# A change to a kernel

A Trainium2 kernel in raw Bass. Each change is traced through the code before it is run; then its result is given, and at the end why.

## The inputs

From the reference program:

~~~python
D_MODEL = 2048
BATCH = 1
SEQ = 256
DEPTH = 1
DEC_BATCH = 1
DEC_SEQ = 32
PAST_LEN = 256
CHUNK = 64
Q_BLOCK = 128
MIX_WIDTH = D_MODEL
W_ATTN = MIX_WIDTH // 2
W_SSM = MIX_WIDTH - W_ATTN
HEAD_DIM = 128
N_HEADS = W_ATTN // HEAD_DIM
SSM_GROUP = 16
N_SSM_GROUPS = W_SSM // SSM_GROUP
SSM_STATE = 64
N_EXPERT_GROUPS = 4
EXPERTS_PER_GROUP = 8
N_EXPERTS = N_EXPERT_GROUPS * EXPERTS_PER_GROUP
TOP_K = 2
D_EXPERT = D_MODEL // 4
MOE_BLOCK = 128
PLE_DIM = 256
ALPHA = (2 * DEPTH) ** 0.25
BETA = (8 * DEPTH) ** -0.25
LN_EPS = 1e-5
kernel_name = 'hymba_sb_s5_hmoe_stream_step'
~~~

The reference program's inputs, by name, type and shape:

~~~text
x_prompt: float32 [1, 256, 2048]
x_sample: float32 [1, 32, 2048]
p_prompt: float32 [1, 1, 256, 256]
p_sample: float32 [1, 1, 32, 256]
cache_k: float32 [1, 1, 256, 8, 128]
cache_v: float32 [1, 1, 256, 8, 128]
state_ssm_re: float32 [1, 1, 64, 64]
state_ssm_im: float32 [1, 1, 64, 64]
ln_in_g: float32 [2048]
ln_in_b: float32 [2048]
w_in: float32 [1, 2048, 4096]
ssm_lam_re: float32 [1, 64, 64]
ssm_lam_im: float32 [1, 64, 64]
ssm_log_step: float32 [1, 64]
ssm_b_re: float32 [1, 64, 64, 16]
ssm_b_im: float32 [1, 64, 64, 16]
ssm_c_re: float32 [1, 64, 16, 64]
ssm_c_im: float32 [1, 64, 16, 64]
ssm_d: float32 [1, 64, 16]
ssm_w_glu: float32 [1, 1024, 1024]
ssm_b_glu: float32 [1, 1024]
g_attn: float32 [1, 1024]
g_ssm: float32 [1, 1024]
w_out: float32 [1, 2048, 2048]
ln1_g: float32 [1, 2048]
ln1_b: float32 [1, 2048]
w_router_group: float32 [1, 2048, 4]
b_router_group: float32 [1, 4]
w_router_expert: float32 [1, 2048, 32]
b_router_expert: float32 [1, 32]
w_exp_gate: float32 [1, 32, 2048, 512]
w_exp_up: float32 [1, 32, 2048, 512]
w_exp_down: float32 [1, 32, 512, 2048]
w_ple_gate: float32 [1, 2048, 2048]
w_ple_proj: float32 [1, 256, 2048]
ln2_g: float32 [1, 2048]
ln2_b: float32 [1, 2048]
~~~

## The kernel

This version passes the check below. Parts that the changes do not touch are left out, as marked.

~~~python
import math
from contextlib import ExitStack
import concourse.bass as bass
from concourse import mybir
P = 128
POOL_PER_PAIR = 84
DVE_PER_CHUNK = 47
F32 = mybir.dt.float32
I32 = mybir.dt.int32
ALU = mybir.AluOpType
ACT = mybir.ActivationFunctionType
AX_X = mybir.AxisListType.X
ds = bass.ds
class OwnOrder:
    def __init__(self, eng, sem):
        self.eng, self.sem, self.base, self.n = eng, sem, 0, 0
# ... lines 17 to 19 left out
    def wait(self):
        self.eng.wait_ge(self.sem, self.base + self.n)
    def enter(self, base):
        self.base, self.n = base, 0
def build(nc, x_prompt, x_sample, p_prompt, p_sample, cache_k, cache_v, state_ssm_re, state_ssm_im,
# ... lines 25 to 30 left out
    _, TP, D = x_prompt.shape
    TS = x_sample.shape[1]
    T = TP + TS
    KC = D // P
# ... lines 35 to 37 left out
    NCH = W // P
# ... lines 39 to 42 left out
    NE, _, FE = w_exp_gate.shape[1:]
# ... lines 44 to 46 left out
    PLC = w_ple_proj.shape[1] // P
    LN_EPS = 1e-5
    ALPHA = 2.0 ** 0.25
    SCALE = float(DH) ** -0.5
    NEG = -1e30
    TT = [(0, P), (P, P), (2 * P, TS)]
    NT = len(TT)
    IN_ORDER = (2, 0, 1)
    assert (TP, TS, PAST, DH, JC, P // NS) == (256, 32, 256, P, 4, 2)
# ... lines 56 to 64 stand in the diff
    p_src = [p_prompt[0, 0, 0:P, :], p_prompt[0, 0, P:2 * P, :], p_sample[0, 0]]
    w_in_v = w_in[0].rearrange("(k p) n -> p k n", p=P)
# ... lines 67 to 82 left out
    RUN = D // 2 // P
    wg_v, wu_v = (w[0].rearrange("e (h p c) f -> p e h c f", h=2, c=RUN) for w in (w_exp_gate, w_exp_up))
# ... lines 85 to 95 stand in the diff
        nvec += n
    with ExitStack() as ctx:
        def sb(name, shape, dt=F32):
            return ctx.enter_context(nc.sbuf_tensor(name, shape, dt))
        def sem(name):
            return ctx.enter_context(nc.semaphore(name))
        bank = ctx.enter_context(nc.psum_tensor("bank", [P, 8, 512], F32))
        xT = sb("xT", [P, KC, T])
        accT = xT
        hT = sb("hT", [P, KC, T])
        mergedT = hT
        w_ring = sb("w_ring", [P, 4, D])
# ... lines 108 to 110 left out
        rows = sb("rows", [P, NT, D])
        DH2, FH = D // 2, FE // 2
        x_exp = rows[:, 0, 0:DH2]
        y_exp = rows[:, 1, 0:DH2]
        xT_exp = sb("xT_exp", [P, KC // 2, 2, B])
# ... lines 116 to 118 left out
        ident = sb("ident", [P, P])
        ones = sb("ones", [P, P])
        upper = sb("upper", [P, P])
# ... lines 122 to 127 stand in the diff
        w_router = sb("w_router", [P, KC, RW])
        b_router = sb("b_router", [P, RW])
        stats = sb("stats", [P, NT, 4, 6])
        mean_var = sb("mean_var", [P, NT, 2])
        var_eps = sb("var_eps", [P, NT])
# ... lines 133 to 140 left out
        SHARE = 3 * D // 8
        SIZE = NTAB + NOV + 1
        tab_f = sb("tab_f", [1, SIZE + NE + 2])
        tab = sb("tab", [1, SIZE + NE + 2], I32)
# ... lines 145 to 209 left out
        io = sb("io", [P, NE])
        route_at, rank_at, place_at = [0], [0], [0]
        def route(*shape):
            return carve(xT_exp[:].rearrange("p k h n -> p (k h n)"), shape, route_at)
        logits = route(NT, RW)
# ... lines 215 to 227 left out
        first_row = carve(hid_flat, (NE,), rank_at)
        more = carve(hid_flat, (NE,), rank_at)
        more_at = carve(hid_flat, (NE,), rank_at)
        jump = carve(sig_flat, (NE,), place_at)
        place = carve(sig_flat, (NT, NE), place_at)
        picked = carve(sig_flat, (NT, NE), place_at)
# ... lines 234 to 250 left out
        zeros_x = hT[:].rearrange("p k t -> p (k t)")[0:B, 2048:2048 + D]
# ... lines 252 to 256 left out
        router_landed = sem("router_landed")
# ... lines 258 to 261 left out
        pad_stored = sem("pad_stored")
# ... lines 263 to 272 left out
        pt_copied = sem("pt_copied")
# ... lines 274 to 279 left out
        w_landed = [sem(f"w_landed{s}") for s in range(4)]
        dense_done = sem("dense_done")
# ... lines 282 to 296 left out
        y_read = sem("y_read")
# ... lines 298 to 326 left out
        rms_ready = sem("rms_ready")
# ... lines 328 to 344 stand in the diff
        pick_ready = sem("pick_ready")
# ... lines 346 to 349 left out
        ew_landed = [sem(f"ew_landed{s}") for s in range(NEW)]
# ... lines 351 to 358 stand in the diff
        hidT_ready = sem("hidT_ready")
# ... lines 360 to 362 left out
        ye_stored = sem("ye_stored")
        plg_sig = sem("plg_sig")
# ... lines 365 to 381 left out
        N_GLU = 4 * NCH
        N_OUT = N_GLU + NCH
# ... lines 384 to 391 stand in the diff
            with eng.If(count > 0):
                with eng.Fori(0, NOV) as i:
# ... lines 394 to 401 stand in the diff
                                  ones[:, 0:2 * JC].rearrange("p (r j) -> p r j", r=2), ALU.mult))
# ... lines 403 to 418 left out
        def _(sp):
            def x_load(t):
                sp.dma_start(rows[0:TT[t][1], t, :], x_src[t]).then_inc(x_landed[t], 16)
# ... lines 422 to 433 left out
            def w_load(slot, wait, src, width=P):
                if wait is not None:
                    sp.wait_ge(dense_done, wait)
                    settled()
                sp.dma_start(w_ring[:, slot, 0:src.shape[1] * width].rearrange("p (k n) -> p k n", n=width),
                             src).then_inc(w_landed[slot], 16)
# ... lines 440 to 455 left out
            for t, (_, m) in enumerate(TT):
                sp.dma_start(p_rows[0:m, t, :], p_src[t]).then_inc(p_landed, 16)
            sp.dma_start(w_router[:, :, 0:NGRP], w_router_group[0].rearrange("(k p) n -> p k n", p=P)).then_inc(router_landed, 16)
# ... lines 459 to 464 stand in the diff
                w_load(s, N_GLU + s - 3, w_glu_v[:, :, 2 * s * P:2 * (s + 1) * P], 2 * P)
# ... lines 466 to 484 left out
            sp.wait_ge(pt_copied, PLC)
            for m in range(4, KC):
# ... lines 487 to 495 stand in the diff
                    settled()
                sp.dma_start(w_ring[:, slot, :].rearrange("p (k n) -> p k n", n=P), w_plg_v[:, :, ds(c * P, P)]).then_inc(w_landed[slot], 16)
                if proj_wait is not None:
# ... lines 499 to 509 stand in the diff
            sp.dma_start(w_ring[:, 2, :], ln2_g[0].partition_broadcast(P)).then_inc(gb2_landed, 16)
            ple_load(EARLY_PLE, 0, 0, N_PLE + 2 * EARLY_PLE - 1, N_PLE + 2 * EARLY_PLE)
# ... lines 512 to 519 left out
            def further(i):
# ... lines 521 to 528 left out
        def _(pool):
# ... lines 530 to 561 left out
            for n, t in enumerate(IN_ORDER):
                m = TT[t][1]
                pool.wait_ge(var_ready, n + 1)
                pool.tensor_tensor(rstd[0:m, t:t + 1], var_eps[0:m, t:t + 1], neg_half[0:m, :], ALU.pow).then_inc(rstd_ready, 1)
# ... lines 566 to 574 stand in the diff
                    pool.wait_ge(bcT_ready, c)
# ... lines 576 to 591 left out
                    return
# ... lines 593 to 623 stand in the diff
                                            rows[0:m, t, :], None).then_inc(rows_sorted, 16)
# ... lines 625 to 630 left out
            for t, (_, m) in enumerate(TT):
                pool.wait_ge(fin_var, t + 1)
                pool.tensor_tensor(rstd[0:m, t:t + 1], var_eps[0:m, t:t + 1], neg_half[0:m, :], ALU.pow).then_inc(fin_rstd, 1)
        @block.scalar
        def _(act):
            def copy(out, in_):
                return act.activation(out, in_, ACT.Copy)
# ... lines 638 to 643 left out
            copy(vecT[:], bank[:, 7, 0:nvec]).then_inc(vecT_copied, 1)
            act.wait_ge(vecT_copied, 1)
            for n, t in enumerate(IN_ORDER):
                m = TT[t][1]
                act.wait_ge(nm_ready, n + 1)
                act.activation(rows[0:m, t, :], rows[0:m, t, :], ACT.Identity, scale=rstd[0:m, t:t + 1],
                               bias=neg_mean[0:m, t:t + 1]).then_inc(xn_ready, 1)
            for k in range(0, KC, 2):
# ... lines 652 to 656 left out
                act.activation(xT[:, k, :], bank[:, k % 4, 0:T], ACT.Identity, scale=vecT[:, a:a + 1],
                               bias=vecT[:, b:b + 1]).then_inc(xt_even, 1)
# ... lines 659 to 734 left out
            act.wait_ge(pad_stored, PAD_STORES)
# ... lines 736 to 739 left out
            copy(last_rows[0:NJ], bank[0:NJ, 6, 0:4 * P].rearrange("p (f n) -> p f n", f=4)).then_inc(last_copied, 1)
# ... lines 741 to 748 left out
            act.activation(rms_s, rms_s, ACT.Sqrt).then_inc(rms_root, 1)
# ... lines 750 to 766 stand in the diff
                if further:
                    move(B)
# ... lines 769 to 777 left out
            def x_load(b, further=False):
                row = act.value_load(tab[0:1, ds(b, 1)], min_val=0, max_val=2 * T)
                def move(n):
                    for h in range(2):
# ... lines 782 to 798 stand in the diff
                act.wait_ge(ew_used, b * NEW + NEW)
                if not first:
                    act.wait_ge(ye_stored, b * 32)
                copy(y_exp[:, 0:512], bank[:, 3, :]).then_inc(ye_act, 1)
# ... lines 803 to 805 left out
            def ple_gate(c, bank_no=7, done=None):
                act.wait_ge(dense_done, done or c * 2 + (N_PLE + 1))
                if not (done and c == 0):
                    act.wait_ge(ple_mul, c)
                act.activation(ple_sig[:], bank[:, bank_no, 0:T], ACT.Sigmoid).then_inc(plg_sig, 1)
            def pair(i, first):
# ... lines 812 to 822 stand in the diff
                pair(i, False)
            with act.Fori(2 * PLE_PAIRS, NE) as b:
                expert(b, False)
            count = further_blocks(act, lambda i: expert(i + NE, False, further=True))
            act.wait_ge(ye_stored, count * 32 + NE * 32)
            act.wait_ge(xe_landed, count * 32 + (NE + 2) * 32)
            copy(all_stored_mark[:], zero_col[0:1, 0:1]).then_inc(all_stored, 1)
# ... lines 830 to 834 left out
        def _(pe):
            def dense(out, weights, moving, n):
                for k in range(n):
                    last_mm = pe.matmul(out, weights(k), moving[:, k, :], start=(k == 0), stop=(k == n - 1))
                return last_mm
            pe.wait_ge(ident_ready, 1)
            pe.wait_ge(vec_landed, 16 * len(vec_list))
            pe.transpose(bank[:, 7, 0:nvec], v_rows, ident[0:nvec, 0:nvec]).then_inc(vecT_ready, 1)
# ... lines 843 to 863 left out
            def bu(c, i, first):
                if not (first and i == 0):
                    pe.wait_ge(bu_used, c * JC + i)
                for r in range(2):
                    mm = pe.matmul(bank[:, 2 + r, 0:T], bcT[32 * i:32 * i + 32, r, :], uT[32 * i:32 * i + 32, :], start=True, stop=True)
                mm.then_inc(bu_ready, 1)
            def y_out(c, h):
                pe.wait_ge(h_ready, c * JC + 2 * h + 2)
                for r in range(2):
                    for i in (2 * h, 2 * h + 1):
                        mm = pe.matmul(bank[32 * i:32 * i + 32, 4, 0:T], bcT[:, 2 + r, 32 * i:32 * i + 32], h_ssm[:, i, r, :],
                                       start=(r == 0), stop=(r == 1))
                mm.then_inc(y_part, 1)
            def chunk(c, cur, prev, first):
# ... lines 878 to 927 left out
                if prev:
# ... lines 929 to 932 left out
                    for t, (t0, m) in enumerate(TT):
                        mm = pe.transpose(bank[0:m, 7, t * P:(t + 1) * P], vT[:, t0:t0 + m], ident[:])
# ... lines 935 to 943 stand in the diff
                    pe.transpose(bank[:, 5, P:2 * P], wgt[:, Z1:Z1 + P], ident[:])
                    pe.transpose(bank[:, 5, 2 * P:3 * P], wgt[:, Z1 + P:Z2], ident[:])
                    pe.transpose(bank[:, 5, 384:416], wgt[0:TS, Z2:Z2 + P], ident[0:TS, 0:TS])
                    pe.transpose(bank[:, 5, 416:448], wgt[0:TS, Z2 + P:Z2 + 2 * P], ident[0:TS, 0:TS])
# ... lines 948 to 953 stand in the diff
                if prev:
# ... lines 955 to 958 left out
                    for t in range(2):
                        pe.matmul(bank[:, 6, P:TP], v_nat[:, t, :], wT[:, (1 + t) * P:(2 + t) * P], start=(t == 0), stop=(t == 1))
# ... lines 961 to 968 stand in the diff
                chunk(c, True, True, False)
# ... lines 970 to 977 left out
            def glu_start(m):
# ... lines 979 to 982 left out
                pe.wait_ge(w_landed[m // 2], 16 * (NCH + 1))
                glu(m, 0, NCH - 1)
            def glu_rest(m):
                pe.wait_ge(z_done, NCH)
                if m >= GLU_AHEAD:
                    pe.wait_ge(w_landed[m // 2], 16 * (NCH + 1))
                if m >= 4:
                    pe.wait_ge(glu_sig, m - 3)
                glu(m, 0 if m >= GLU_AHEAD else NCH - 1, NCH).then_inc(dense_done, 1)
# ... lines 992 to 1000 left out
            pe.wait_ge(y_read, NCH)
            dense(bank[:, 4, 0:T], lambda k: ones[:], asq, NCH).then_inc(ass_ready, 1)
# ... lines 1003 to 1012 left out
            for m in range(NCH):
# ... lines 1014 to 1025 stand in the diff
                for s in range(4):
                    if k0 == 0:
                        pe.wait_ge(w_landed[s], 16 * (NCH + 2))
                    else:
                        pe.wait_ge(merged_s, NCH)
                    w = w_ring[:, s, :].rearrange("p (k n) -> p k n", n=P)
                    for k in range(k0, k1):
# ... lines 1033 to 1071 stand in the diff
            pe.matmul(bank[:, 1, NE:2 * NE], upper[:], pick[:, 1, :], start=False, stop=True)
            for out, lhs2, m in ((bank[0:TS, 1, 2 * NE:3 * NE], upper[0:TS, 0:TS], TS), (bank[:, 1, 3 * NE:4 * NE], ones[0:TS, :], P)):
# ... lines 1074 to 1077 left out
            def x_turn(b):
                pe.wait_ge(xe_landed, b * 32 + 32)
                for c in range(KC // 2):
                    mm = pe.transpose(bank[:, 1 + c // 4, (c % 4) * P:(c % 4 + 1) * P],
# ... lines 1082 to 1089 stand in the diff
                    w = e_ring[:, 2 * s:2 * s + 2, :].rearrange("p b (k f) -> p (b k) f", f=FE)
                    for c in range(RUN):
# ... lines 1092 to 1115 left out
            def ple_gate(c):
                pe.wait_ge(w_landed[0], c * 16 + 16 * (NCH + 3 + KC // 4 - EARLY_PLE))
                pe.wait_ge(ple_mul, c)
                w = w_ring[:, 0, :].rearrange("p (k n) -> p k n", n=P)
                dense(bank[:, 7, 0:T], lambda k: w[:, k, :], hT, KC).then_inc(dense_done, 1)
            def ple_proj(c):
                pe.wait_ge(w_landed[1], c * 16 + 16 * (NCH + 2 + KC // 4))
                pe.wait_ge(plg_sig, c + 1)
                w = w_ring[:, 1, 0:PLC * P].rearrange("p (k n) -> p k n", n=P)
                dense(bank[:, 7, 0:T], lambda k: w[:, k, :], pT, PLC).then_inc(dense_done, 1)
# ... lines 1126 to 1143 stand in the diff
            with pe.Fori(1, PLE_PAIRS) as i:
                pair(i, False)
            with pe.Fori(2 * PLE_PAIRS, NE) as b:
                expert(b, False)
            count = further_blocks(pe, lambda i: expert(i + NE, False))
            pe.wait_ge(ple_done, KC)
            pe.wait_ge(ye_act, count + NE)
            pe.wait_ge(ye_dve, count + NE)
            def acc_rows(t):
                t0, m = TT[t]
# ... lines 1154 to 1169 left out
        def _(dve):
# ... lines 1171 to 1179 left out
            def row_stats(t, m, src):
                for q in range(4):
                    own(dve.bn_stats(stats[0:m, t, q, :], src(q)))
                own.wait()
                own(dve.bn_aggr(mean_var[0:m, t, :], stats[0:m, t].rearrange("p q s -> p (q s)")))
                own.wait()
                return dve.tensor_scalar(var_eps[0:m, t:t + 1], mean_var[0:m, t, 1:2], LN_EPS, None, ALU.add)
            def neg_mean_of(t, m):
                return dve.scalar_tensor_tensor(out=neg_mean[0:m, t:t + 1], in0=mean_var[0:m, t, 0:1], scalar=-1.0,
                                                in1=rstd[0:m, t:t + 1], op0=ALU.mult, op1=ALU.mult)
# ... lines 1190 to 1300 left out
                    own(dve.tensor_copy(d_c, vecT[:, ds(c + vec_at["ssm_d"], 1)]))
# ... lines 1302 to 1353 left out
            dve.tensor_scalar(rms_a, bank[:, 4, 0:T], 1.0 / W, LN_EPS, ALU.mult, ALU.add).then_inc(ms_ready, 1)
# ... lines 1355 to 1358 left out
            dve.wait_ge(sss_ready, 1)
# ... lines 1360 to 1390 stand in the diff
            def iob(n):
                return io[:, 0:n].unsqueeze(1).to_broadcast([P, NT, n])
# ... lines 1393 to 1434 left out
            rank = counts[:, 0:3 * NE].rearrange("p (t e) -> p t e", t=NT)
            def over_tiles(v):
                return v.unsqueeze(1).to_broadcast([P, NT, NE])
# ... lines 1438 to 1444 left out
            own(dve.tensor_tensor_scan(more_at, more, zb, 0.0, ALU.add, ALU.add))
# ... lines 1446 to 1452 stand in the diff
                own(dve.tensor_tensor(picked, pk, place, ALU.mult))
                own.wait()
                own(dve.tensor_reduce(sums[:, k, :], picked, AX_X, ALU.add))
                own.wait()
# ... lines 1457 to 1467 stand in the diff
            dve.tensor_copy(idx[:, 2:4, :], sums[:, 2:4, :]).then_inc(idx_ready, 1)
            fr, mr, ma = first_row[0:1, :], more[0:1, :], more_at[0:1, :]
# ... lines 1470 to 1502 left out
            dve.tensor_copy(tab[:], tab_f[:]).then_inc(tab_ready, 1)
# ... lines 1504 to 1510 stand in the diff
                dve.wait_ge(gmul_ready, b + 1)
# ... lines 1512 to 1514 left out
                dve.tensor_copy(hidT[:].rearrange("p c h n -> p (c h n)"), bank[:, 5, 0:FC * B]).then_inc(hidT_copied, 1)
# ... lines 1516 to 1518 left out
                if not first:
                    dve.wait_ge(ye_stored, b * 32)
                dve.tensor_copy(y_exp[:, 512:DH2], bank[:, 4, :]).then_inc(ye_dve, 1)
            def ple(c, bank_no=7, done=None):
                dve.wait_ge(dense_done, done or c * 2 + (N_PLE + 2))
                dve.wait_ge(plg_sig, c + 1)
                if not (done and c == 0):
                    dve.wait_ge(ple_done, c)
                dve.tensor_tensor(ple_tmp[:], ple_sig[:], bank[:, bank_no, 0:T], ALU.mult).then_inc(ple_mul, 1)
                dve.wait_ge(ple_mul, c + 1)
                v, h = (u[:, ds(c, 1), :].rearrange("p a t -> p (a t)") for u in (accT, hT))
                dve.scalar_tensor_tensor(out=v, in0=h, scalar=ALPHA, in1=ple_tmp[:], op0=ALU.mult, op1=ALU.add).then_inc(ple_done, 1)
            def pair(i, first):
# ... lines 1532 to 1538 stand in the diff
                pair(i, False)
            with dve.Fori(2 * PLE_PAIRS, NE) as b:
                expert(b, False)
            further_blocks(dve, lambda i: expert(i + NE, False))
            for t, (_, m) in enumerate(TT):
                dve.tensor_scalar(gate1_diag[0:m, t, :], ident[0:m, :], gate1[0:m, t:t + 1], None, ALU.mult).then_inc(diag_ready, 1)
            dve.wait_ge(gb2_landed, 32)
            def fin_add(t):
# ... lines 1547 to 1549 left out
                b0 = 4 * (t % 2)
# ... lines 1551 to 1555 left out
                dve.tensor_scalar(neg_mean[0:m, t:t + 1], row_sum[0:m, t:t + 1], -1.0 / D, None, ALU.mult).then_inc(fin_nm, 1)
# ... lines 1557 to 1597 left out
~~~

## The check

Each version is built for the chip and then run in the instruction-level simulator with its race detector on. The run must end, and the outputs must be finite and agree with the reference within bounds. A version can fail by a data race, a semaphore race, a deadlock, NaN or inf, wrong values, a read of memory that it has not written, or a refusal by the build. The simulator fills memory that was never written with NaN and refuses most reads of bytes that still belong to an earlier tile.

## Change 1, to the kernel above

~~~diff
--- before.py
+++ after.py
@@ -56,9 +56,9 @@
     B = 64
     MB = -(-T // B)
     NOV = T * 2 // B
-    assert NOV % 3 == 0
+    assert NOV == 3 * (8 // 2 - 1)
     XROWS = 2 * T + B
-    YROWS = (NE + NOV) * B
+    YROWS = 2 * T + B + NOV * B
     RW = NGRP + NE
     x_src = [x_prompt[0, 0:P, :], x_prompt[0, P:2 * P, :], x_sample[0]]
     y_dst = [y_prompt[0, 0:P, :], y_prompt[0, P:2 * P, :], y_sample[0]]
@@ -85,11 +85,11 @@
     wd_v = w_exp_down[0].rearrange("e (h p c) n -> p e h c n", h=2, c=2)
     xs_dram = nc.dram_tensor("rows_by_expert", (XROWS, D), F32, kind="Internal").ap()
     ys_dram = nc.dram_tensor("expert_rows_out", (YROWS, D), F32, kind="Internal").ap()
-    ys_more = ys_dram[NE * B:YROWS, :].rearrange("(b r) n -> r b n", r=B)
-    ys_rest = ys_dram[0:NE * B, :].rearrange("(b r) n -> r b n", r=B)[B // 4:B]
+    ys_more = ys_dram[XROWS:YROWS, :].rearrange("(b r) n -> r b n", r=B)
     vec_list = [("ln_in_g", ln_in_g, KC), ("ln_in_b", ln_in_b, KC), ("g_attn", g_attn[0], NCH),
                 ("g_ssm", g_ssm[0], NCH), ("b_glu", ssm_b_glu[0], NCH),
-                ("ssm_d", ssm_d[0].rearrange("g n -> (g n)"), NCH)]
+                ("ssm_d", ssm_d[0].rearrange("g n -> (g n)"), NCH),
+                ("ln1_g", ln1_g[0], KC), ("ln1_b", ln1_b[0], KC)]
     vec_at, nvec = {}, 0
     for name, _, n in vec_list:
         vec_at[name] = nvec
@@ -122,6 +122,7 @@
         neg_half = sb("neg_half", [P, 1])
         zero_col = sb("zero_col", [P, 1])
         vecT = sb("vecT", [P, nvec])
+        gain_x = sb("gain_x", [P, 2, 2, RUN])
         pT = sb("pT", [P, PLC, T])
         ple_sig = sb("ple_sig", [P, T])
         ple_tmp = sb("ple_tmp", [P, T])
@@ -328,17 +329,14 @@
         merged_a = sem("merged_a")
         merged_s = sem("merged_s")
         res_ready = sem("res_ready")
-        nat_ready = sem("nat_ready")
+        nat_ready = [sem(f"nat_ready{t}") for t in range(NT)]
         var1_ready = sem("var1_ready")
         rstd1_ready = sem("rstd1_ready")
         nm1_ready = sem("nm1_ready")
         xh_ready = sem("xh_ready")
-        gb1_landed = sem("gb1_landed")
-        hg_ready = sem("hg_ready")
-        h_rows_pool = sem("h_rows_pool")
-        h_rows_dve = sem("h_rows_dve")
         hT_ready = sem("hT_ready")
-        hT_copied = sem("hT_copied")
+        hT_act = sem("hT_act")
+        hT_dve = sem("hT_dve")
         logits_ready = sem("logits_ready")
         exp_in = sem("exp_in")
         exp_out = sem("exp_out")
@@ -351,8 +349,8 @@
         ew_used = sem("ew_used")
         xe_landed = sem("xe_landed")
         xeT_ready = sem("xeT_ready")
-        xeT_act = sem("xeT_act")
-        xeT_dve = sem("xeT_dve")
+        xeT_gain = sem("xeT_gain")
+        xeT_copied = sem("xeT_copied")
         gsig_ready = sem("gsig_ready")
         gmul_ready = sem("gmul_ready")
         hid_ready = sem("hid_ready")
@@ -384,8 +382,9 @@
         N_PLE = N_OUT + KC
         EARLY_GATE, EARLY_PROJ = (1, 2), (3, 4)
         EARLY_PLE = 2
+        EARLY_BANK = (6, 5)
         PLE_PAIRS = KC - EARLY_PLE
-        PAD_STORES = 16 * (1 + NOV // 3 + NCH)
+        PAD_STORES = 16 * (2 + NOV // 3)
         LAST_C = NCH
         def further_blocks(eng, body):
             count = eng.value_load(tab[0:1, NTAB + NOV:NTAB + NOV + 1], min_val=0, max_val=NOV)
@@ -394,8 +393,8 @@
                     with eng.If(count > i):
                         body(i)
             return count
-        def hT_bank(t, q):
-            return bank[:, 4 + q, :] if t == 0 else bank[:, q, :] if t == 1 else bank[:, 5, 4 * q * TS:4 * (q + 1) * TS]
+        def turn_bank(n):
+            return 4 + n % 3
         def table(eng, own, c, cb, tp1, tp2):
             w = tb[:, cb]
             own(eng.tensor_tensor(w[:, :, :, 0], par[:, 1:3, ds(c * JC, JC)],
@@ -459,6 +458,8 @@
             sp.dma_start(w_router[:, :, NGRP:RW], w_router_expert[0].rearrange("(k p) n -> p k n", p=P)).then_inc(router_landed, 16)
             sp.dma_start(b_router[:, 0:NGRP], b_router_group[0].partition_broadcast(P)).then_inc(router_landed, 16)
             sp.dma_start(b_router[:, NGRP:RW], b_router_expert[0].partition_broadcast(P)).then_inc(router_landed, 16)
+            for i, v in enumerate((ln1_g, ln1_b)):
+                sp.dma_start(gain_x[:, i], v[0].rearrange("(h p c) -> p h c", h=2, c=RUN)).then_inc(router_landed, 16)
             with sp.Fori(1, NCH) as c:
                 chunk(c, False)
             for s in range(4):
@@ -487,9 +488,6 @@
                 w_load(m % 4, N_OUT + m - 3, w_out_v[:, :, m * P:(m + 1) * P])
                 if m % 2:
                     expert_piece(0, 0, (m - 4) // 2, True)
-            sp.wait_ge(dense_done, N_PLE)
-            sp.dma_start(w_ring[:, 2, :], ln1_g[0].partition_broadcast(P)).then_inc(gb1_landed, 16)
-            sp.dma_start(w_ring[:, 3, :], ln1_b[0].partition_broadcast(P)).then_inc(gb1_landed, 16)
             def ple_load(c, slot, at, gate_wait, proj_wait):
                 if gate_wait is not None:
                     sp.wait_ge(dense_done, gate_wait)
@@ -499,11 +497,9 @@
                     sp.wait_ge(dense_done, proj_wait)
                     settled()
                 sp.dma_start(w_ring[:, 1, at:at + PLC * P].rearrange("p (k n) -> p k n", n=P), w_plp_v[:, :, ds(c * P, P)]).then_inc(w_landed[1], 16)
-            ple_load(0, 0, 0, None, None)
-            sp.wait_ge(h_rows_pool, NT)
-            sp.wait_ge(h_rows_dve, NT)
-            for c in range(1, EARLY_PLE):
-                ple_load(c, c + 1, c * PLC * P, None, None)
+            for c in range(EARLY_PLE):
+                ple_load(c, 2 * c, c * PLC * P, N_PLE - 3 + 2 * c, N_PLE - 2 + 2 * c)
+            sp.wait_ge(dense_done, N_PLE)
             sp.dma_start(w_ring[:, 3, :], ln2_b[0].partition_broadcast(P)).then_inc(gb2_landed, 16)
             sp.wait_ge(dense_done, N_PLE + EARLY_GATE[1])
             sp.wait_ge(xe_landed, 32)
@@ -566,9 +562,6 @@
             own(pool.memset(zeros_x, 0.0))
             pool.wait_ge(coef_ready, 1)
             pool.wait_ge(xt_ready, KC)
-            def clear_rest(c):
-                n = NE // NCH
-                pool.dma_start(ys_rest[:, ds(c * n, n), :], zeros_x[B // 4:B, :].unsqueeze(1).to_broadcast([B - B // 4, n, D])).then_inc(pad_stored, 16)
             def chunk(c, cb, first, early_chunk=False):
                 pool.wait_ge(bc_landed, c * 64 + 64)
                 if not first:
@@ -593,31 +586,24 @@
                 pool.wait_ge(last_ready, (c - 1) * JC)
                 pool.wait_ge(coef_ready, 1)
                 table(pool, own, c, cb, tp1, tp2).then_inc(table_ready, 1)
-                clear_rest(c)
             chunk(0, 0, True, True)
             table(pool, own, 1, 1, tp1, tp2).then_inc(table_ready, 1)
             chunk(1, 1, False, True)
             pool.dma_start(xs_dram[2 * T:XROWS, :], zeros_x).then_inc(pad_stored, 16)
-            for i in range(0, NOV, 3):
-                pool.dma_start(ys_more[:, i:i + 3, :], zeros_x.unsqueeze(1).to_broadcast([B, 3, D])).then_inc(pad_stored, 16)
-            clear_rest(0)
-            clear_rest(1)
+            pool.dma_start(ys_dram[2 * T:XROWS, :], zeros_x).then_inc(pad_stored, 16)
             base = own.base + own.n
             with pool.Fori(1, NCH // 2) as i:
                 own.enter((i - 1) * POOL_PER_PAIR + base)
                 chunk(i * 2, 0, False)
+                pool.dma_start(ys_more[:, ds(i * 3 - 3, 3), :], zeros_x.unsqueeze(1).to_broadcast([B, 3, D])).then_inc(pad_stored, 16)
                 chunk(i * 2 + 1, 1, False)
                 assert own.n == POOL_PER_PAIR, own.n
             own.enter(base + (NCH // 2 - 1) * POOL_PER_PAIR)
             for t, (_, m) in enumerate(TT):
                 pool.wait_ge(var1_ready, t + 1)
                 pool.tensor_tensor(rstd[0:m, t:t + 1], var_eps[0:m, t:t + 1], neg_half[0:m, :], ALU.pow).then_inc(rstd1_ready, 1)
-            for t, (_, m) in enumerate(TT):
-                pool.wait_ge(hg_ready, t + 1)
-                pool.tensor_tensor(rows[0:m, t, 0:SHARE], rows[0:m, t, 0:SHARE], w_ring[0:m, 3, 0:SHARE], ALU.add).then_inc(h_rows_pool, 1)
             pool.wait_ge(idx_ready, 1)
-            pool.wait_ge(h_rows_pool, NT)
-            pool.wait_ge(h_rows_dve, NT)
+            pool.wait_ge(xh_ready, NT)
             for k in range(2):
                 for t, (_, m) in enumerate(TT):
                     pool.indirect_dma_start(xs_dram[:, :], bass.IndirectOffsetOnAxis(ap=idx[0:m, k, t:t + 1], axis=0),
@@ -750,17 +736,27 @@
             for k in range(PLC):
                 act.wait_ge(pt_ready, k + 1)
                 copy(pT[:, k, :], bank[:, 4 if k else 6, 0:T]).then_inc(pt_copied, 1)
-            for t, (_, m) in enumerate(TT):
+            def normalise(t):
+                m = TT[t][1]
                 act.wait_ge(nm1_ready, t + 1)
-                b0 = 4 * (t % 2)
+                b0 = 4 if t == 0 else 0
                 act.activation(rows[0:m, t, :], bank[0:m, b0:b0 + 4, :].rearrange("p b n -> p (b n)"), ACT.Identity,
                                scale=rstd[0:m, t:t + 1], bias=neg_mean[0:m, t:t + 1]).then_inc(xh_ready, 1)
-            for t in range(2):
-                for q in range(4):
-                    act.wait_ge(hT_ready, 4 * t + q + 1)
-                    copy(hT[:, 4 * q:4 * q + 4, t * P:(t + 1) * P], hT_bank(t, q).rearrange("p (k n) -> p k n", k=4)).then_inc(hT_copied, 1)
-            act.wait_ge(hT_ready, 9)
-            copy(hT[:, :, TP:T], bank[:, 5, :].rearrange("p (k n) -> p k n", k=KC)).then_inc(hT_copied, 1)
+            def hT_even(n):
+                t, q = n // 4, n % 4
+                act.wait_ge(hT_ready, n + 1)
+                for j in (0, 2):
+                    k = 4 * q + j
+                    a, b = vec_at["ln1_g"] + k, vec_at["ln1_b"] + k
+                    act.activation(hT[:, k, t * P:(t + 1) * P], bank[:, turn_bank(n), j * P:(j + 1) * P], ACT.Identity,
+                                   scale=vecT[:, a:a + 1], bias=vecT[:, b:b + 1]).then_inc(hT_act, 1)
+            normalise(0)
+            normalise(1)
+            for n in range(6):
+                hT_even(n)
+            normalise(2)
+            for n in range(6, 8):
+                hT_even(n)
             act.wait_ge(exp_in, 1)
             act.activation(e5, d5, ACT.Exp).then_inc(exp_out, 1)
             def by_size(b, further, move):
@@ -782,17 +778,15 @@
                         act.dma_start(x_exp[h * B:h * B + n, :], xs_dram[ds(row, n), h * DH2:(h + 1) * DH2]).then_inc(xe_landed, 16)
                 by_size(b, further, move)
             def y_store(b, further):
+                row = b * B + (XROWS - NE * B) if further else act.value_load(tab[0:1, ds(b, 1)], min_val=0, max_val=2 * T)
                 def move(n):
                     for h in range(2):
-                        act.dma_start(ys_dram[ds(b * B, n), h * DH2:(h + 1) * DH2], y_exp[h * B:h * B + n, :]).then_inc(ye_stored, 16)
+                        act.dma_start(ys_dram[ds(row, n), h * DH2:(h + 1) * DH2], y_exp[h * B:h * B + n, :]).then_inc(ye_stored, 16)
                 by_size(b, further, move)
-            def x_copy(b):
-                act.wait_ge(xeT_ready, b + 1)
-                copy(xT_exp[:, 0:4].rearrange("p k h n -> p (k h n)"), bank[:, 1, :]).then_inc(xeT_act, 1)
             def expert(b, first, middle=None, further=False):
                 act.wait_ge(ew_used, b * NEW + NGU)
                 act.activation(sig_exp[:], bank[:, 0, 0:FH], ACT.Sigmoid).then_inc(gsig_ready, 1)
-                x_copy(b + 1)
+                act.wait_ge(xeT_ready, b + 2)
                 x_load(b + 2, further)
                 if middle is not None:
                     middle()
@@ -812,11 +806,11 @@
                 expert(i * 2, first, lambda: ple_gate(i + EARLY_PLE))
                 expert(i * 2 + 1, False)
             for c in range(EARLY_PLE):
-                ple_gate(c, 7 - c, N_PLE + EARLY_GATE[c])
+                ple_gate(c, EARLY_BANK[c], N_PLE + EARLY_GATE[c])
             act.wait_ge(tab_ready, 1)
             act.wait_ge(rows_sorted, 16 * 2 * NT)
             x_load(0)
-            x_copy(0)
+            act.wait_ge(xeT_ready, 1)
             x_load(1)
             pair(0, True)
             with act.Fori(1, PLE_PAIRS) as i:
@@ -935,9 +929,6 @@
                     mm.then_inc(vn_ready, 1)
                 if cur:
                     bu(c, 2, False)
-                    if prev:
-                        pe.wait_ge(y_read, c)
-                    y_out(c, 0)
                 if prev:
                     pe.wait_ge(wgt_ready, c)
                     pe.transpose(bank[:, 5, 0:P], wgt[:, 0:P], ident[:])
@@ -948,6 +939,10 @@
                     pe.transpose(bank[0:TS, 5, 448:480], wgt[0:TS, Z2 + PAST:ZW], ident[0:TS, 0:TS]).then_inc(wT_ready, 1)
                 if cur:
                     proj(c, 3, not prev)
+                    bu(c, 3, False)
+                    if prev:
+                        pe.wait_ge(y_read, c)
+                    y_out(c, 0)
                 if not cur:
                     for m in range(4):
                         glu_rest(m)
@@ -961,8 +956,6 @@
                     for t in range(2):
                         pe.matmul(bank[:, 6, TP:T], cv[:, t, :], wT[:, 384 + 32 * t:416 + 32 * t], start=(t == 0), stop=False)
                     pe.matmul(bank[:, 6, TP:T], v_nat[0:TS, 2, :], wT[0:TS, 448:480], start=False, stop=True).then_inc(a_ready, 1)
-                if cur:
-                    bu(c, 3, False)
             chunk(0, True, False, True)
             chunk(1, True, True, True)
             with pe.Fori(2, NCH) as c:
@@ -1014,12 +1007,12 @@
                 pe.wait_ge(ssq_ready, m + 1)
                 mm = pe.matmul(bank[:, 5, 0:T], ones[:], sq[:, m], start=(m == 0), stop=(m == NCH - 1))
             mm.then_inc(sss_ready, 1)
-            def out_group(i):
-                for s in range(4):
-                    pe.wait_ge(w_landed[s], i * 16 + 16 * (NCH + 2))
-                    pe.wait_ge(res_ready, i * 4 + (s - 3))
-                    w = w_ring[:, s, :].rearrange("p (k n) -> p k n", n=P)
-                    dense(bank[:, s, 0:T], lambda k: w[:, k, :], mergedT, KC).then_inc(dense_done, 1)
+            def natural(t, c):
+                t0, m = TT[t]
+                b0 = 4 if t == 0 else 0
+                mm = pe.transpose(bank[0:m, b0 + c // 4, (c % 4) * P:(c % 4 + 1) * P], xT[:, c, t0:t0 + m], ident[:])
+                if c % 4 == 3:
+                    mm.then_inc(nat_ready[t], 1)
             pe.wait_ge(merged_a, NCH)
             pe.wait_ge(glu_sig, NCH)
             for k0, k1 in ((0, NCH), (NCH, KC)):
@@ -1033,39 +1026,69 @@
                         mm = pe.matmul(bank[:, s, 0:T], w[:, k, :], mergedT[:, k, :], start=(k == 0), stop=(k == KC - 1))
                     if k1 == KC:
                         mm.then_inc(dense_done, 1)
-            with pe.Fori(1, KC // 4) as i:
-                out_group(i)
-            pe.wait_ge(res_ready, KC)
             pe.wait_ge(ms_ready, 2)
             pe.wait_ge(last_copied, 1)
-            for t, (t0, m) in enumerate(TT):
-                if t >= 2:
-                    pe.wait_ge(xh_ready, t - 1)
+            pe.wait_ge(pt_copied, PLC)
+            for m in range(4, KC):
+                pe.wait_ge(w_landed[m % 4], m // 4 * 16 + 16 * (NCH + 2))
+                pe.wait_ge(res_ready, m - 1)
+                w = w_ring[:, m % 4, :].rearrange("p (k n) -> p k n", n=P)
+                dense(bank[:, 2 + m % 2, 0:T], lambda k: w[:, k, :], mergedT, KC).then_inc(dense_done, 1)
+                pe.wait_ge(res_ready, m)
+                for c in range(0 if m == 4 else m - 1, m):
+                    natural(0, c)
+                    if c < KC // 2:
+                        natural(1, c)
+            for c in range(KC // 2, 3 * KC // 4):
+                natural(1, c)
+            pe.wait_ge(res_ready, KC)
+            natural(0, KC - 1)
+            for c in range(3 * KC // 4, KC):
+                natural(1, c)
+            def turn(t, q):
+                t0, m = TT[t]
+                n = 4 * t + q
+                if n >= 3:
+                    pe.wait_ge(hT_act, 2 * min(n, 8) - 4)
+                    pe.wait_ge(hT_dve, 2 * min(n, 8) - 4)
+                for k in range(KC if t == 2 else 4):
+                    mm = pe.transpose(bank[:, turn_bank(n), k * m:(k + 1) * m], rows[0:m, t, (4 * q + k) * P:(4 * q + k + 1) * P], ident[0:m, 0:m])
+                mm.then_inc(hT_ready, 1)
+            def route(t):
+                t0, m = TT[t]
                 for k in range(KC):
-                    mm = pe.transpose(bank[0:m, 4 * (t % 2) + k // 4, (k % 4) * P:(k % 4 + 1) * P], xT[:, k, t0:t0 + m], ident[:])
-                mm.then_inc(nat_ready, 1)
-            for t, (t0, m) in enumerate(TT):
-                pe.wait_ge(h_rows_pool, t + 1)
-                pe.wait_ge(h_rows_dve, t + 1)
-                pe.wait_ge(xh_ready, (2, 3, 3)[t])
-                if t == 2:
-                    pe.wait_ge(hT_copied, 2)
-                for q in range(4):
-                    for k in range(4):
-                        mm = pe.transpose(hT_bank(t, q)[:, k * m:(k + 1) * m], rows[0:m, t, (4 * q + k) * P:(4 * q + k + 1) * P], ident[0:m, 0:m])
-                    if t < 2:
-                        mm.then_inc(hT_ready, 1)
-                if t == 2:
-                    mm.then_inc(hT_ready, 1)
-                if t == 0:
-                    pe.wait_ge(router_landed, 64)
-                for k in range(KC):
-                    if k % 4 == 0 and t < 2:
-                        pe.wait_ge(hT_copied, 4 * t + 4 if k == 0 and t == 0 else 4 * t + k // 4 + 1)
+                    if t < 2 and k % 4 == 0:
+                        pe.wait_ge(hT_act, 8 * t + k // 2 + 2)
+                        pe.wait_ge(hT_dve, 8 * t + k // 2 + 2)
                     elif k == 0:
-                        pe.wait_ge(hT_copied, 9)
-                    mm = pe.matmul(bank[0:m, 4, t * RW:(t + 1) * RW], hT[:, k, t0:t0 + m], w_router[:, k, :], start=(k == 0), stop=(k == KC - 1))
+                        pe.wait_ge(hT_dve, 17)
+                    mm = pe.matmul(bank[0:m, 7, t * RW:(t + 1) * RW], hT[:, k, t0:t0 + m], w_router[:, k, :], start=(k == 0), stop=(k == KC - 1))
                 mm.then_inc(logits_ready, 1)
+            pe.wait_ge(xh_ready, 1)
+            for q in range(4):
+                turn(0, q)
+            pe.wait_ge(xh_ready, 2)
+            for c in range(KC):
+                natural(2, c)
+            for q in range(4):
+                turn(1, q)
+            pe.wait_ge(router_landed, 96)
+            route(0)
+            route(1)
+            pe.wait_ge(xh_ready, 3)
+            turn(2, 0)
+            route(2)
+            def early_gate(c):
+                slot = 2 * c
+                pe.wait_ge(w_landed[slot], 16 * (NCH + 2 + KC // 4))
+                w = w_ring[:, slot, :].rearrange("p (k n) -> p k n", n=P)
+                dense(bank[:, EARLY_BANK[c], 0:T], lambda k: w[:, k, :], hT, KC).then_inc(dense_done, 1)
+            def early_proj(c):
+                pe.wait_ge(w_landed[1], 16 * (EARLY_PLE - 1 + NCH + 2 + KC // 4))
+                pe.wait_ge(plg_sig, c + 1)
+                w = w_ring[:, 1, c * PLC * P:(c + 1) * PLC * P].rearrange("p (k n) -> p k n", n=P)
+                dense(bank[:, EARLY_BANK[c], 0:T], lambda k: w[:, k, :], pT, PLC).then_inc(dense_done, 1)
+            early_gate(0)
             pe.wait_ge(pick_ready, 1)
             pe.matmul(bank[:, 1, 0:NE], upper[:], pick[:, 0, :], start=True, stop=True)
             pe.matmul(bank[:, 1, NE:2 * NE], ones[:], pick[:, 0, :], start=True, stop=False)
@@ -1082,8 +1105,7 @@
                                       x_exp.rearrange("r (p c) -> r c p", c=RUN)[:, c, :], ident[:])
                 mm.then_inc(xeT_ready, 1)
             def expert(b, first, middle=None):
-                pe.wait_ge(xeT_act, b + 1)
-                pe.wait_ge(xeT_dve, b + 1)
+                pe.wait_ge(xeT_copied, b + 1)
                 gu = bank[:, 0, :].rearrange("p (g n) -> p g n", g=2)
                 for s in range(NGU):
                     pe.wait_ge(ew_landed[s], b * 16 + 16)
@@ -1126,18 +1148,9 @@
             def pair(i, first):
                 expert(i * 2, first, lambda: ple_gate(i + EARLY_PLE))
                 expert(i * 2 + 1, False, lambda: ple_proj(i + EARLY_PLE))
-            for c in range(EARLY_PLE + 1):
-                if c < EARLY_PLE:
-                    slot = (0, 2)[c]
-                    pe.wait_ge(w_landed[slot], 16 * (NCH + 2 + KC // 4))
-                    w = w_ring[:, slot, :].rearrange("p (k n) -> p k n", n=P)
-                    dense(bank[:, 7 - c, 0:T], lambda k: w[:, k, :], hT, KC).then_inc(dense_done, 1)
-                if c == 0:
-                    pe.wait_ge(w_landed[1], 16 * (EARLY_PLE - 1 + NCH + 2 + KC // 4))
-                else:
-                    pe.wait_ge(plg_sig, c)
-                    w = w_ring[:, 1, (c - 1) * PLC * P:c * PLC * P].rearrange("p (k n) -> p k n", n=P)
-                    dense(bank[:, 8 - c, 0:T], lambda k: w[:, k, :], pT, PLC).then_inc(dense_done, 1)
+            early_gate(1)
+            early_proj(0)
+            early_proj(1)
             pe.wait_ge(idx_ready, 1)
             x_turn(0)
             pair(0, True)
@@ -1360,31 +1373,61 @@
             dve.wait_ge(rms_ready, 1)
             dve.tensor_scalar(rms_s, bank[:, 5, 0:T], 1.0 / W, LN_EPS, ALU.mult, ALU.add).then_inc(ms_ready, 1)
             merge(1, NCH, ssmT, "g_ssm", merged_s)
-            with dve.Fori(0, KC // 4) as i:
-                for s in range(4):
-                    dve.wait_ge(dense_done, i * 4 + (N_OUT + s + 1))
-                    v = xT[:, ds(i * 4 + s, 1), :].rearrange("p a t -> p (a t)")
-                    dve.scalar_tensor_tensor(out=v, in0=v, scalar=ALPHA, in1=bank[:, s, 0:T], op0=ALU.mult,
-                                             op1=ALU.add).then_inc(res_ready, 1)
-            def ln1_gain(t, m):
-                dve.wait_ge(xh_ready, t + 1)
-                dve.tensor_tensor(rows[0:m, t, :], rows[0:m, t, :], w_ring[0:m, 2, :], ALU.mult).then_inc(hg_ready, 1)
-                dve.wait_ge(hg_ready, t + 1)
-                dve.tensor_tensor(rows[0:m, t, SHARE:D], rows[0:m, t, SHARE:D], w_ring[0:m, 3, SHARE:D], ALU.add).then_inc(h_rows_dve, 1)
             own(dve.memset(logits, 0.0))
-            for t, (_, m) in enumerate(TT):
-                dve.wait_ge(nat_ready, t + 1)
-                row_stats(t, m, lambda q: bank[0:m, 4 * (t % 2) + q, :]).then_inc(var1_ready, 1)
+            def h_stats(t, q):
+                m = TT[t][1]
+                dve.wait_ge(nat_ready[t], q + 1)
+                own(dve.bn_stats(stats[0:m, t, q, :], bank[0:m, (4 if t == 0 else 0) + q, :]))
+            def h_var(t):
+                m = TT[t][1]
+                own.wait()
+                own(dve.bn_aggr(mean_var[0:m, t, :], stats[0:m, t].rearrange("p q s -> p (q s)")))
+                own.wait()
+                dve.tensor_scalar(var_eps[0:m, t:t + 1], mean_var[0:m, t, 1:2], LN_EPS, None, ALU.add).then_inc(var1_ready, 1)
+            def h_mean(t):
                 dve.wait_ge(rstd1_ready, t + 1)
-                neg_mean_of(t, m).then_inc(nm1_ready, 1)
-                if t == 0:
-                    dve.wait_ge(gb1_landed, 32)
-                if t:
-                    ln1_gain(t - 1, P)
-            ln1_gain(NT - 1, TS)
+                neg_mean_of(t, TT[t][1]).then_inc(nm1_ready, 1)
+            def hT_odd(n):
+                t, q = n // 4, n % 4
+                dve.wait_ge(hT_ready, n + 1)
+                for j in (1, 3):
+                    k = 4 * q + j
+                    a, b = vec_at["ln1_g"] + k, vec_at["ln1_b"] + k
+                    dve.tensor_scalar(hT[:, k, t * P:(t + 1) * P], bank[:, turn_bank(n), j * P:(j + 1) * P],
+                                      vecT[:, a:a + 1], vecT[:, b:b + 1], ALU.mult, ALU.add).then_inc(hT_dve, 1)
+            for m in range(KC):
+                dve.wait_ge(dense_done, N_OUT + m + 1)
+                v = xT[:, m, :]
+                dve.scalar_tensor_tensor(out=v, in0=v, scalar=ALPHA, in1=bank[:, m if m < 4 else 2 + m % 2, 0:T], op0=ALU.mult,
+                                         op1=ALU.add).then_inc(res_ready, 1)
+                if m in (4, 8, 12):
+                    h_stats(0, m // 4 - 1)
+                if m in (4, 8):
+                    h_stats(1, m // 4 - 1)
+            h_stats(0, 3)
+            h_var(0)
+            h_stats(1, 2)
+            h_mean(0)
+            h_stats(1, 3)
+            h_var(1)
+            h_mean(1)
+            for n in range(4):
+                hT_odd(n)
+            for q in range(4):
+                h_stats(2, q)
+            h_var(2)
+            hT_odd(4)
+            h_mean(2)
+            for n in range(5, 8):
+                hT_odd(n)
+            dve.wait_ge(hT_ready, 9)
+            gb = [vecT[:, vec_at[v]:vec_at[v] + KC].unsqueeze(2).to_broadcast([P, KC, TS]) for v in ("ln1_g", "ln1_b")]
+            own(dve.tensor_tensor(hT[:, :, TP:T], bank[:, turn_bank(8), :].rearrange("p (k n) -> p k n", k=KC), gb[0], ALU.mult))
+            own.wait()
+            dve.tensor_tensor(hT[:, :, TP:T], hT[:, :, TP:T], gb[1], ALU.add).then_inc(hT_dve, 1)
             dve.wait_ge(logits_ready, NT)
             for t, (_, m) in enumerate(TT):
-                own(dve.tensor_tensor(logits[0:m, t, :], bank[0:m, 4, t * RW:(t + 1) * RW], b_router[0:m, :], ALU.add))
+                own(dve.tensor_tensor(logits[0:m, t, :], bank[0:m, 7, t * RW:(t + 1) * RW], b_router[0:m, :], ALU.add))
             own.wait()
             def bc(v, n):
                 return v.unsqueeze(2).to_broadcast([P, NT, n])
@@ -1446,7 +1489,7 @@
             own.wait()
             own(dve.tensor_tensor(more_at, more_at, more, ALU.subtract))
             own.wait()
-            own(dve.scalar_tensor_tensor(out=jump, in0=more_at, scalar=float(NE - 1), in1=io[:], op0=ALU.add, op1=ALU.subtract))
+            own(dve.scalar_tensor_tensor(out=jump, in0=more_at, scalar=float(B), in1=first_row, op0=ALU.mult, op1=ALU.subtract))
             own(dve.tensor_tensor(place, rank, over_tiles(first_row), ALU.add))
             own.wait()
             def sum_picked(k, pk):
@@ -1457,11 +1500,11 @@
             sum_picked(0, pick1)
             sum_picked(1, pick2)
             dve.tensor_copy(idx[:, 0:2, :], sums[:, 0:2, :]).then_inc(idx_ready, 1)
-            own(dve.scalar_tensor_tensor(out=place, in0=rank, scalar=float(B), in1=over_tiles(jump), op0=ALU.is_ge, op1=ALU.mult))
-            own.wait()
-            own(dve.tensor_tensor(place, place, over_tiles(io[:]), ALU.add))
-            own.wait()
-            own(dve.scalar_tensor_tensor(out=place, in0=place, scalar=float(B), in1=rank, op0=ALU.mult, op1=ALU.add))
+            own(dve.tensor_scalar(jump, jump, float(XROWS - B), None, ALU.add))
+            own.wait()
+            own(dve.scalar_tensor_tensor(out=picked, in0=rank, scalar=float(B), in1=over_tiles(jump), op0=ALU.is_ge, op1=ALU.mult))
+            own.wait()
+            own(dve.tensor_tensor(place, place, picked, ALU.add))
             own.wait()
             sum_picked(2, pick1)
             sum_picked(3, pick2)
@@ -1504,7 +1547,10 @@
             dve.wait_ge(tab_ready, 1)
             def x_copy(b):
                 dve.wait_ge(xeT_ready, b + 1)
-                dve.tensor_copy(xT_exp[:, 4:8].rearrange("p k h n -> p (k h n)"), bank[:, 2, :]).then_inc(xeT_dve, 1)
+                gx, bx = (gain_x[:, i].rearrange("p h c -> p c h").unsqueeze(3).to_broadcast([P, RUN, 2, B]) for i in range(2))
+                dve.tensor_tensor(xT_exp[:], bank[:, 1:3, :].rearrange("p b (c h n) -> p (b c) h n", h=2, n=B), gx, ALU.mult).then_inc(xeT_gain, 1)
+                dve.wait_ge(xeT_gain, b + 1)
+                dve.tensor_tensor(xT_exp[:], xT_exp[:], bx, ALU.add).then_inc(xeT_copied, 1)
             def expert(b, first, middle=None):
                 dve.wait_ge(gsig_ready, b + 1)
                 dve.tensor_tensor(hid[:], bank[:, 0, 0:FH], sig_exp[:], ALU.mult).then_inc(gmul_ready, 1)
@@ -1532,7 +1578,8 @@
                 expert(i * 2, first)
                 expert(i * 2 + 1, False, lambda: ple(i + EARLY_PLE))
             for c in range(EARLY_PLE):
-                ple(c, 7 - c, N_PLE + EARLY_PROJ[c])
+                ple(c, EARLY_BANK[c], N_PLE + EARLY_PROJ[c])
+            dve.wait_ge(router_landed, 96)
             x_copy(0)
             pair(0, True)
             with dve.Fori(1, PLE_PAIRS) as i:
~~~

### Trace

1. Hunks in order.
- Constants: `YROWS` = 576 + 576 = 1152, `ys_more` starts at `XROWS`, `ys_rest` is gone, `vec_list` gains `ln1_g` and `ln1_b` (nvec 64 to 96), and `gain_x` is new.
- Semaphores: `nat_ready` per tile, `hT_act`/`hT_dve`, `xeT_gain`/`xeT_copied`. `EARLY_BANK` = (6, 5), `PAD_STORES` = 80, `turn_bank(n)` = 4 + n % 3.
- SP: two more `router_landed` loads, gb1 loads removed, new waits in `ple_load`.
- Pool: pad stores moved into the loop, the bias add removed, the scatter waits on `xh_ready`.
- ACT: `normalise`, `hT_even`, a new `y_store` row, `x_copy` removed.
- PE: `bu(c, 3)` and `y_out(c, 0)` moved; the out projection uses banks 2/3; new `natural`, `turn`, `route` (bank 7), `early_gate`, `early_proj`.
- DVE: unrolled residual, `h_stats`, `hT_odd`, new `jump`/`place`, `x_copy` with gain and bias.

2. Pad counts. T = 288, NOV = 9 = 3·3, so the assert holds. Pool issues xs pad, ys pad and three loop stores (`ds(i*3-3, 3)` for i = 1..3, blocks 0..8): 5·16 = 80 = `PAD_STORES`. No `own` call is added to the loop. This agrees.

3. Vector transpose. `bank[:, 7, 0:nvec]` with 96 columns and `ident[0:96, 0:96]` are legal. The allocation of `v_rows` is left out.

4. Out projection. PE at m ≥ 4 writes bank 2 + m % 2 after `res_ready >= m - 1`, meaning residuals 0..m-2 are done. m=4 writes bank 2 after residual 2, m=5 writes bank 3 after residual 3, m=15 writes bank 3 after residual 13. Each is the last reader of that bank. `natural(1, c)` writes banks 0 and 1 from m=4, after `res_ready >= 4`. `natural(1, 8..11)` writes bank 2 after `res_ready >= 15`, so residual 14 has read it; `natural(1, 12..15)` writes bank 3 after `res_ready >= 16`. Tile 0 goes to banks 4..7 behind `ms_ready`, `last_copied` and `pt_copied`. No fault here.

5. Deadlock test. DVE `h_stats(0, 0)` after residual 4 needs `nat_ready[0] >= 1`, raised at c=3 in PE trip m=4, which needs only `res_ready >= 4`. After residual 8: c=7 comes in trip m=8, needing 8. After residual 12: c=11 in trip m=12. `h_stats(1, 1)` needs c=7 < 8, trip m=8. During `h_stats(0, 0)` on bank 4, PE writes c=4 into bank 5, a different bank. In the tail, `turn(1, q)` for n = 4..7 needs `hT_act`, `hT_dve` ≥ 4, 6, 8, 10; DVE reaches 8 before `h_stats(2)`, and `natural(2)` precedes these turns. `turn(1, 3)` needs `hT_odd(4)`, which follows `h_var(2)`, fed by `natural(2)`. `hT_even(5)` needs `hT_ready >= 6`, n=5, reachable. `normalise(2)` needs `h_mean(2)`, after `hT_odd(4)`. No cycle appears.

6. `turn` write against readers. `turn(0, 0..2)` writes banks 4, 5, 6 after `xh_ready >= 1`, when `normalise(0)` has read banks 4..7 and the stats precede `nm1_ready`. n=3 reuses bank 4 after both counters reach 2, the readers of n=0. `natural(2)` writes banks 0..3 after `xh_ready >= 2`. n=8 waits for 12, the readers of n=5 in bank 6 = `turn_bank(8)`. The writes are ordered.

7. Readers of the turned bank. ACT: `act.wait_ge(hT_ready, n + 1)`, then reads `bank[:, turn_bank(n), j * P:(j + 1) * P]` for j = 0, 2. DVE: `dve.wait_ge(hT_ready, n + 1)`, then reads the same `turn_bank(n)` for j = 1, 3. For n=0 both read bank 4, all 128 partitions, at disjoint columns. Does any line order them? ACT arrives after `normalise(1)`, which waits `nm1_ready >= 2`, raised by DVE's `h_mean(1)` just before `hT_odd(0)`. That orders ACT after `h_mean(1)` only. `hT_even` never waits on `hT_dve`, and `hT_odd` never waits on `hT_act`. For each n = 0..7 both engines are released by one `hT_ready` increment and may read the one bank together. The Trainium skill, page "PSUM — Partial Sum Buffer", states that a ScalarE read and a VectorE read in one bank and quadrant collide even at disjoint columns, raising an error and returning wrong data. The removed code gave each turned bank to ACT alone. This is an unordered two-engine access to banks 4, 5, 6, for n = 0..7.

8. `hT` overwrites `mergedT`. The writes follow `hT_ready`, raised after the last dense matmul. `route(t)` waits for counts 8t + 2, 4, 6, 8, matching q = 0..3; `route(2)` waits 17 = 16 + 1. Bank 7 was last read by `normalise(0)`. The three groups use `start=True` one after another, and only bits are cleared. DVE reads after `logits_ready >= 3`. Closed.

9. Early PLE. `early_gate(0)` writes bank 6 after `route(2)`, whose wait for `hT_dve >= 17` covers the read of bank 6. `early_gate(1)` writes bank 5, last read at n=7, covered by the 16 in `route(1)`. SP: c=0 loads slot 0 after `dense_done >= N_PLE - 3` (m=12 done, the last user) and slot 1 after `N_PLE - 2` (m=13). c=1 loads slot 2 after `N_PLE - 1` (m=14). Slot 3 takes `ln2_b` after `N_PLE`. The order gate0, gate1, proj0, proj1 gives N_PLE + 1..4, as in `EARLY_GATE`, `EARLY_PROJ`. The two `w_landed[1]` waits are unchanged.

10. Router counts. Six loads make 96, waited on by PE and by DVE before `gain_x` is read. `gain_x[p, i, h, c]` matches column h·1024 + 8p + c of the transposed rows. Scattered rows now hold the normalised value, and `x_copy` applies gain and bias with one PSUM input. The lines of `expert` that call `x_turn(b + 1)` and `x_copy(b + 1)` are left out.

11. Index arithmetic. For rank ≥ B, `place` = rank + first_row + 64·more_at − first_row + 512 = 576 + 64·more_at + (rank − 64), the first further block. `y_store` for further b = 32 + i gives 576 + 64i. These agree. Ordinary blocks now store at overlapping rows of `ys_dram`, row to row + n; `wait_ge(ye_stored, b * 32)` precedes the `y_exp` copy of block b, so its store follows the earlier ones. `by_size` is left out. `dve.tensor_scalar(jump, jump, ...)` follows several `own.wait()` calls after the write of `jump`.

12. Chunk reorder. `bu(c, 3)` waits `bu_used >= c·JC + 3` and now precedes the attention matmuls; `y_out(c, 0)` follows it and needs `h_ready >= 4c + 2`. The DVE chunk order that decides a cycle is left out.

13. Weighing. The counts, indices and waits on the printed lines close. The fault that the printed lines show is step 7: ACT and DVE read the same PSUM bank and quadrants with no ordering, first bank 4 at n=0, on every trip. The forecast is a PSUM bank conflict reported as a data race; the reorder of step 12 stays an open, lower risk.

Verdict before the run: it fails with a data race (chance of passing: 30 in 100).

### Result

The version failed with a data race.

~~~text
PsumBankConflict: PSUM bank conflict (core 0): Activation READ(bank) and the earlier DVE READ(bank) both use PSUM bank 4, partitions 0-31, and nothing orders them: the earlier instruction is DVE instruction #692 and engine Activation is only synchronized with DVE instructions through #690.
Prior Instruction I-4912 : DVE TensorScalarPtr out=[dt.float32@hT_set+864:[[4608, 128], [1, 128]]] in=[dt.float32@bank_set+2432:[[4096, 128], [1, 128]], dt.float32@vecT_set+67:[[96, 128], [1, 1]], dt.float32@vecT_set+83:[[96, 128], [1, 1]]] op0=AluOpType.mult reverse0=False op1=AluOpType.add reverse1=False apply_transpose=False is_tensor_scalar_addr=False is_scalar_tensor_tensor=False is_tensor_tensor_scan=False negate_second_output=False  update:S[hT_dve]++1
Current Instruction I-1209 : ACT Activation wait:S[hT_ready]>=1 out=[dt.float32@hT_set:[[4608, 128], [1, 128]]] in=[dt.float32@bank_set+2048:[[4096, 128], [1, 128]], dt.float32@vecT_set+80:[[96, 128], [1, 1]], dt.float32@vecT_set+64:[[96, 128], [1, 1]], 0] func=ActivationFunctionType.Identity  update:S[hT_act]++1
~~~

## Trying a fix

Step 7 found this fault: I-4912 is the `hT_odd(0)` read of bank 4 on DVE (#692), I-1209 the `hT_even(0)` read on Activation, synchronized only through #690. A repair can order the two readers of each turned bank; one wait in `hT_even` does so for n = 0..7, banks 4 to 6.

~~~diff
--- before.py
+++ after.py
@@ -746,4 +746,5 @@
                 t, q = n // 4, n % 4
                 act.wait_ge(hT_ready, n + 1)
+                act.wait_ge(hT_dve, 2 * n + 2)
                 for j in (0, 2):
                     k = 4 * q + j
~~~

`hT_odd(n)` brings `hT_dve` to 2n + 2, so ACT reads a bank only after both DVE reads of it; PE's waits on both counters protect reuse. DVE never waits on ACT directly here. `hT_odd(5)` needs `turn(1, 1)`, which needs only `hT_even(2)`, and `normalise(2)` follows `h_mean(2)`, so no cycle appears. A later fault in the left-out expert lines or overlapping stores is the main risk; passing is more likely than not. Chance of passing: 74 in 100.

The patched version passed the check.

The run confirms that the added wait cures the race, though not on a chip, where the patched version was not run. Each turn n = 0..7 keeps its two readers but loses the overlap of their reads of one bank. The forecast's "which needs only `hT_even(2)`" is false: `turn(1, 1)` also waits for `hT_dve >= 6`, and follows `natural(2)`. A wait on `hT_act` in `hT_odd` was another place to mend (not run).

## Why change 1 failed

The deciding rule is stated by the Trainium skill, page "PSUM — Partial Sum Buffer": two engines that access one bank and quadrant at the same time collide, read against read and at disjoint columns too. Before the change, ACT alone copied each `hT_bank`. That page reports status 1004 and wrong read data, so on a chip the failing version's reads could return wrong data if they overlap in time (not run).

The trace in hindsight. Step 7 decided it, with the right bank and turn. Steps 1 and 11 give false numbers, since both take `XROWS` as 576 where `2 * T + B` = 640. `YROWS` is 640 + 576 = 1216, not 1152. In step 11 the added constant `XROWS - B` is 576, not 512, and the first further block starts at row 640, not 576, for both `place` and `y_store`. The two still agree, so that conclusion of step 11 stands. Steps 3, 10, 11 and 12 rested on left-out lines (`v_rows`, `expert`, `by_size`, the DVE chunk order). The patched version leaves those places unchanged and passes, which settles the step 12 doubt for the simulator only. The trace named no second fault, and none showed.

To carry over. When a change shares the evacuation of a PSUM result between ScalarE and VectorE, check that the split is by bank (or quadrant) or that a semaphore orders the two. A split by columns of one bank, on the same quadrants and behind only a common ready semaphore, leaves the two free to collide even when both only read.
